# A change to a kernel

A Trainium2 kernel in raw Bass. Each change is traced through the code before it is run; then its result is given, and at the end why.

## The inputs

From the reference program:

~~~python
D_MODEL = 1024
BATCH = 1
SEQ = 256
DEPTH = 1
GRID_W = 64
CTX_LEN = 256
CHUNK = 128
RET_HEADS = 4
RET_DK = 128
RET_DV = 128
ML_HEADS = 4
ML_DH = 128
RET_W = RET_HEADS * RET_DK
RET_VW = RET_HEADS * RET_DV
ML_W = ML_HEADS * ML_DH
N_ML_GATES = 4 * ML_HEADS
FFN_HIDDEN = -((-8 * D_MODEL) // (3 * 256)) * 256
ROPE_BASE = 10000.0
EPS = 1e-6
IN_WIDTHS = (RET_W, RET_W, RET_VW, RET_VW, ML_W, ML_W, ML_W, ML_W, N_ML_GATES, D_MODEL, D_MODEL)
IN_COLS = sum(IN_WIDTHS)
DEPTH_2 = 2
NORM_EPS = 1e-6
NEG_INF = -1e30
A_HEADS = 8
A_KV_HEADS = 2
A_HEAD_DIM = 64
WINDOW = 128
A_BLOCK = 128
B_WIDTH = 512
B_GROUPS = 4
B_CHUNK = 128
C_HEADS = 8
C_Q_LORA = 384
C_KV_LORA = 256
C_NOPE = 64
C_ROPE = 32
C_V = 64
C_BLOCK = 128
D_WIDTH = 512
D_CONV = 3
N_EXPERTS = 16
EXPERT_FF = 1024
EC_FACTOR = 2
A_Q_W = A_HEADS * A_HEAD_DIM
A_KV_W = A_KV_HEADS * A_HEAD_DIM
EVEN_CTX_COLS = 2 * A_KV_W
EVEN_IN = EVEN_CTX_COLS + A_Q_W + 2 * B_WIDTH
EVEN_OUT = A_Q_W + B_WIDTH
def setup_inputs(seed=0):
    out = dict(first_inputs(seed))
    for name, value in second_inputs(seed + 1).items():
        if name != "x":
            out[name + "_2"] = value
    return out
def setup_inputs(seed=0):
    import zlib
    import numpy as np
    out = dict(_drawn_inputs(seed))
    spreads = {}
    factors = {'norm1_gain': 4.389,
     'norm2_gain': 7.098,
     'mod_b_2': 3.621,
     'norm2_g_2': 3.657,
     'ev_sink_2': 8.0,
     'ev_sgu_norm_g_2': 5.561,
     'ev_sgu_b_2': 2.891,
     'od_q_norm_g_2': 8.0,
     'od_w_uq_2': 2.916,
     'od_kv_norm_g_2': 8.0}
    for name, (base, spread) in spreads.items():
        noise = np.random.default_rng([zlib.crc32(name.encode()), seed]).standard_normal(out[name].shape)
        drawn = base * np.exp(spread * noise) if base else spread * noise
        out[name] = jnp.asarray(drawn.astype(out[name].dtype))
    for name, factor in factors.items():
        out[name] = (out[name] * factor).astype(out[name].dtype)
    return out
~~~

## The kernel

This version passes the check below. Parts that the changes do not touch are left out, as marked.

~~~python
from contextlib import ExitStack
import concourse.bass as bass
import numpy as np
from concourse import mybir
F32 = mybir.dt.float32
ACT = mybir.ActivationFunctionType
ALU = mybir.AluOpType
AX = mybir.AxisListType.X
P = 128
D = 1024
KD = D // P
N = 256
# ... lines 13 to 17 left out
EARLY, SLOTS = 6, 7
E = 16
CAP = 32
FF = 1024
# ... lines 22 to 25 left out
C_ID, C_LE, C_GE, C_ONE, C_SWAP, C_SEL, C_IOTA, C_PICK, C_RT, C_END = 0, 128, 256, 384, 512, 640, 644, 676, 680, 714
# ... lines 27 to 33 left out
def rope_table(per_head, heads):
    half = per_head // 2
# ... lines 36 to 41 left out
    assert cos.shape[0] == half
    return (np.tile(np.concatenate([cos, cos]), (heads, 1)),
            np.tile(np.concatenate([-sin, sin]), (heads, 1)))
def swap_matrix(size, per_head, start=0):
    m = np.zeros((P, P), np.float32)
    half = per_head // 2
    for i in range(start, size):
        o = (i - start) % per_head
        m[i + half if o < half else i - half, i] = 1.0
    return m
def shape_constants():
# ... lines 53 to 67 left out
    c[:, C_IOTA:C_IOTA + CAP] = np.arange(1, CAP + 1)
# ... lines 69 to 95 left out
def weight_blocks(w):
# ... lines 97 to 123 left out
        both = np.concatenate([w_f[:, FFN * s + 256 * b:FFN * s + 256 * b + 256] for s in range(2)], axis=1)
# ... lines 125 to 131 left out
    w8("eq", ev, 256, 512)
    w8("ew", ev, 1280, 512)
    w8("eu", ev, 768, 512)
    pairs = [64 * h + d for j in range(4) for h in (j, j + 4) for d in range(64)]
# ... lines 136 to 142 stand in the diff
    w8("ogb", od, 672, 512)
    w8("ukv", w["od_w_ukv_2"][0], 0, D)
    w8("uq", w["od_w_uq_2"][0], 0, 768)
    w8("ogc", od, 1184, 512)
# ... lines 147 to 153 stand in the diff
    for a in (w["exp_w1_2"], w["exp_w3_2"], w["exp_w2_2"]):
        parts.append(a.reshape(DEPTH2, E, 2, 4, P, FF).transpose(0, 1, 2, 4, 3, 5).reshape(DEPTH2, E, 2, P, 4 * FF))
    return np.stack(parts, axis=2).reshape(DEPTH2, E, 6, P, 4 * FF)
def vector_columns(w):
# ... lines 158 to 181 left out
def laid_out(w):
# ... lines 183 to 186 left out
    out["weights"] = np.concatenate([a.reshape(-1) for _, _, a in named_blocks if a is not None])
# ... lines 188 to 193 left out
class Jobs:
    def __init__(self, banks, filled, drained):
        self.banks, self.filled, self.drained = banks, filled, drained
        self.place, self.turns = {}, [0] * 8
        self.next_bank, self.next_late = 0, 4
    def new(self, job, late=False):
        assert job not in self.place, job
        if late:
# ... lines 202 to 204 left out
        self.turns[b] += 1
        self.place[job] = (b, self.turns[b])
        return self.turns[b]
    def at(self, job):
        return self.place[job]
    def bank(self, job):
        return self.banks[:, self.at(job)[0], :]
# ... lines 212 to 219 left out
    def is_drained(self, job):
        b, turn = self.at(job)
        return self.drained[b], turn
class Lane:
    def __init__(self, jobs, own, flag):
        self.jobs, self.own, self.flag = jobs, own, flag
# ... lines 226 to 237 left out
def two_blocks(nc, t, widths, out):
    with ExitStack() as ctx:
        def sb(name, cols):
            return ctx.enter_context(nc.sbuf_tensor(name, [P, cols], F32))
        semaphores = {}
        def flag(name):
            if name not in semaphores:
                semaphores[name] = ctx.enter_context(nc.semaphore(name))
            return semaphores[name]
# ... lines 247 to 263 left out
        banks = ctx.enter_context(nc.psum_tensor("banks", [P, 8, 512], F32))
        def carve(at, *shape):
            n = int(np.prod(shape))
            assert at + n <= 16384, (at, shape)
            v = arena[:, at:at + n]
            if len(shape) == 1:
                return v
            names = "abcd"[:len(shape)]
            return v.rearrange(f"p ({' '.join(names)}) -> p {' '.join(names)}",
                               **dict(zip(names[1:], shape[1:])))
        ident = const[:, C_ID:C_ID + P]
# ... lines 275 to 277 left out
        iota = const[:, C_IOTA:C_IOTA + CAP]
# ... lines 279 to 343 left out
        x_g = carve(14336, 512)
        x_gT = carve(14848, 512)
        x_sil = carve(15360, 512)
        sel_of = [hT[:].rearrange("p a b c -> p (a b c)")[:, 1024 * s:1024 * s + 1024]
                  .rearrange("p (c n) -> p c n", c=TC) for s in range(4)]
        def y_of(l, s, g):
            if g == 0:
                return hT[:].rearrange("p a b c -> p (a b c)")[:, 2048 * s + 1024:2048 * s + 2048]
            return carve(1024 * (2 - l) * (g - 1) + 1024 * s, D)
        def x_slots(l):
            return carve(0, E, KD, CAP * (2 - l))
        def gathered_four(l, s, quarter, k):
            return x_slots(l)[:, 4 * quarter:4 * quarter + 4, k, CAP * s:CAP * s + CAP]
        def late_work(l, e):
            streams = ((0, 1), (0,))[l]
# ... lines 359 to 365 stand in the diff
        mk = carve(14816, N)
        no = carve(15072, N)
        router_part = [carve(15360, N), carve(15616, N)]
# ... lines 369 to 377 left out
        index = {name: i for i, (name, _, _) in enumerate(blocks)}
        place, before, landed = {}, {}, {}
        beside = {"x0_2": SLOTS + 2, "x0_8": SLOTS, "x1_7": SLOTS, "x1_8": SLOTS + 1, "x1_9": SLOTS + 2}
        LAST_BLOCKS = [f"x{l}_{6 * E - 1}" for l in range(DEPTH2)]
        holder, turns = [None] * SLOTS, [0] * (SLOTS + 3)
        n = 0
        for name, _, _ in blocks:
            if name in beside:
                s = beside[name]
                turns[s] += s - SLOTS
            else:
                if name == "ekv":
                    n = EARLY
                s = n % (EARLY if index[name] < index["ekv"] else SLOTS)
# ... lines 392 to 394 left out
            turns[s] += name not in LAST_BLOCKS
            landed[name] = 16 * turns[s]
# ... lines 397 to 399 left out
        mod_order = list(MOD_STREAMS)
        filled = [flag(f"psum_filled_{b}") for b in range(8)]
        drained = [flag(f"psum_drained_{b}") for b in range(8)]
# ... lines 403 to 408 stand in the diff
            return ring[:, place[name], 0:4096 // width * width].rearrange("p (k n) -> p k n", n=width)
        def scattered(name):
            if name[1] == "0":
                return [carve(12288, 2048), flat(sel_of[1]), flat(sel_of[3])]
            return [carve(10240, 2048), carve(13312, 1024), phase[:, 0:1024]]
        def expert_rows(name):
            s = place[name]
            if s == SLOTS + 1:
                parts = [cT[:, 0:4, :], cT[:, 4:8, :], hT[:, 1, 0:4, :], hT[:, 1, 4:8, :]]
                return [flat(a) for a in parts]
            if s == SLOTS + 2:
                return [a[:, FF * i:FF * i + FF] for a in scattered(name) for i in range(a.shape[1] // FF)]
            base = carve(4096, 4096) if s == SLOTS else ring[:, s, :]
            return [base[:, FF * k:FF * k + FF] for k in range(4)]
# ... lines 423 to 436 left out
        def _(eng):
            mm = nc.tensor.matmul
            def used(name, job):
                last_job[name] = job
            def turn(job, pieces):
                o = jobs.bank(job)
                for at, src in pieces:
                    k = src.shape[0]
                    m = src.shape[1]
                    ins = nc.tensor.transpose(o[0:m, at:at + k], src, ident[0:k, 0:k])
                return ins
            def mod_rows(l, b):
                eng.wait_ge(*arrives(f"{l}{b}"))
# ... lines 450 to 454 left out
                for r in range(2):
                    for g in range(4):
                        k = 4 * r + g
                        ins = mm(o[32 * g:32 * g + 32, :], sil_c[:, k, :], w[:, k, :],
                                 start=(r == 0), stop=(r == 1), skip_group_check=True)
                ins.then_inc(*jobs.fills(job))
                used(f"{l}{b}", job)
            def mod_cols(l, b):
# ... lines 463 to 467 left out
                for c in range(4):
                    ins = mm(o[:, 2 * c:2 * c + 2], modrow[:, P * c:P * c + P], const[:, C_SEL:C_SEL + 2],
# ... lines 470 to 480 left out
            def sil_row(v):
                for half in range(2):
                    job = f"sil{v}{half}"
# ... lines 484 to 486 left out
                    for k in range(4):
                        ins = mm(o[:, P * k:P * k + P], sil_c[:, 4 * half + k, v:v + 1].broadcast_to((P, P)), ident,
                                 start=True, stop=True)
                    ins.then_inc(*jobs.fills(job))
            def sum_squares(tag, s):
# ... lines 492 to 494 left out
                for k in range(KD):
# ... lines 496 to 498 left out
                    ins = mm(o[:, 0:N], ones, hT[:, s, k, :], start=(k == 0), stop=(k == KD - 1))
# ... lines 500 to 503 left out
            def project(pieces, first=()):
                for j, (dst, terms) in enumerate(pieces):
                    for i, (a, b) in enumerate(terms):
# ... lines 507 to 509 left out
                        ins = mm(dst, a, b, start=(i == 0), stop=(i == len(terms) - 1))
# ... lines 511 to 524 left out
            for s in (1, 0):
# ... lines 526 to 530 left out
                for r in range(2):
                    for g in range(4):
                        k = 2 * g + r
                        ins = mm(o[32 * g:32 * g + 32, 0:N], mg_w[:, k, :], hT[:, s, k, :],
                                 start=(r == 0), stop=(r == 1), skip_group_check=True)
# ... lines 536 to 542 left out
            for n in ("rk", "rv", "mk", "mv"):
                eng.wait_ge(*arrives(n))
# ... lines 545 to 563 left out
                if n == "rk":
# ... lines 565 to 576 left out
                    mm(o[:, 0:64], mc[0:64, :].broadcast_to((64, P)), ident[0:64, 0:64], start=True, stop=True).then_inc(*jobs.fills("mc_rep"))
# ... lines 578 to 598 left out
            for n in ("rq", "mq", "rg", "mo"):
                eng.wait_ge(*arrives(n))
# ... lines 601 to 633 left out
            def branch_gate(b, a):
                eng.wait_ge(*arrives(f"bg{b}"))
# ... lines 636 to 695 left out
            eng.wait_ge(*arrives("r_up"))
            eng.wait_ge(*arrives("m_up"))
# ... lines 698 to 712 left out
            for b in range(2):
                eng.wait_ge(*arrives(f"wo{b}"))
# ... lines 715 to 725 left out
            for b in range(KF // 2):
                eng.wait_ge(*arrives(f"fi{b}"))
# ... lines 728 to 739 left out
            for b in range(KD):
                eng.wait_ge(*arrives(f"fo{b}"))
# ... lines 742 to 772 left out
            eng.wait_ge(*arrives("ekv"))
            even_kv(1)
            def conv_inputs(n, a):
                eng.wait_ge(*arrives(n))
# ... lines 777 to 792 left out
            def attention(tag, tiles, p, pT, scores, values):
                T = len(tiles)
                for i in range(T + PV_BEHIND):
                    if i < T:
# ... lines 797 to 801 left out
                        for y in range(2):
                            job = f"{tag}_s{i}{y}"
                            a, b = scores(s, c, j, y)
                            mm(jobs.bank(job)[:, 0:b.shape[-1]], a, b, start=True, stop=True).then_inc(*jobs.fills(job))
# ... lines 806 to 846 left out
            eng.wait_ge(*arrives("eq"))
# ... lines 848 to 863 left out
            for n in ("ew", "eu"):
                eng.wait_ge(*arrives(n))
# ... lines 866 to 878 left out
            def routing_bias(l, streams):
# ... lines 880 to 884 left out
                mm(jobs.bank(job)[:, 0:m], ones, bias_part[:, 0:m], start=True, stop=True).then_inc(*jobs.fills(job))
            def routing_round(l, streams, a):
                for s in streams:
# ... lines 888 to 893 left out
                    for j in range(2):
                        mm(o[32 * j:32 * j + 32, 0:N], router_w[:, 2 * a + j, :], (xT, cT)[s][:, 2 * a + j, :],
                           start=(a == 0), stop=(a == 3), skip_group_check=True)
                    for j in range(2):
                        ins = mm(o[64 + 32 * j:96 + 32 * j, 0:N], ones[:, 0:32], hT[:, s, 2 * a + j, :],
                                 start=(a == 0), stop=(a == 3), skip_group_check=True)
                    if a == 3:
                        ins.then_inc(*jobs.fills(job))
            def tokens_turned(l, s, c, a):
# ... lines 903 to 906 left out
                for j in range(4):
                    ins = mm(o[:, P * j:P * j + P], (xT, cT)[s][:, 4 * a + j, P * c:P * c + P], ident,
# ... lines 909 to 915 left out
            for b in range(2):
                eng.wait_ge(*arrives(f"eo{b}"))
                w = slot(f"eo{b}", 512)
                for a in range(4):
# ... lines 920 to 924 left out
                    for i, k in enumerate(order):
# ... lines 926 to 931 left out
                        ins = mm(o[:, :], w[:, k, P * a:P * a + P], e_cat[:, k, :], start=(i == 0), stop=(i == 7))
# ... lines 933 to 935 left out
                    if 4 * b + a in (2, 4, 6, 7):
                        routing_round(0, (0, 1), (2, 4, 6, 7).index(4 * b + a))
                used(f"eo{b}", job)
            def filler(o, n):
                for _ in range(n):
                    ins = mm(o, ones, const[:, 0:N], start=True, stop=True)
                return ins
            def routed(l, streams):
# ... lines 944 to 947 left out
                for s in streams:
                    eng.wait_ge(*jobs.is_drained(f"rl{l}{s}"))
                    for c in range(TC):
                        n = 17 * (2 * s + c)
                        ins = mm(o[:, n:n + 17], router_part[s][:, P * c:P * c + P],
                                 const[:, C_RT + 17 * s:C_RT + 17 * s + 17], start=True, stop=True)
                ins.then_inc(*jobs.fills(job))
                half = (3, 1)[l]
                token_tiles = [(s, c, a) for s in streams for c in range(TC) for a in range(2)]
                for s, c, a in token_tiles[:half]:
# ... lines 958 to 962 left out
                for s, c, a in token_tiles[half:]:
# ... lines 964 to 966 left out
                if l == 1:
                    filler(jobs.bank(f"fill{l}")[:, 0:N], 4)
# ... lines 969 to 972 left out
                filler(jobs.bank(f"fill{l}")[:, 0:N], 2).then_inc(*jobs.fills(f"fill{l}"))
# ... lines 974 to 981 left out
            def gather_four(l, s, quarter, a):
                job = f"gq{l}{s}{quarter}{a}"
                if quarter >= 2:
                    eng.wait_ge(flag("selection_rest"), l + 1)
                if jobs.new(job, late=(quarter >= 1 or a == 1)) > 1:
# ... lines 987 to 992 left out
            def gate_rows_turned(l, s, g):
                job = f"GT{l}{s}{g}"
                eng.wait_ge(flag("weighted"), sum(len(q) for q in ([0, 1], [0])[:l]) + s + 1)
                if jobs.new(job, late=True) > 1:
# ... lines 997 to 999 left out
            def combine(l, s, g, n, late):
                job = f"cb{l}{s}{g}{n}"
                if n == 0:
                    eng.wait_ge(flag("y_by_act"), E * l + 4 * g + 4)
                    eng.wait_ge(flag("y_by_dve"), E * l + 4 * g + 4)
                    eng.wait_ge(*jobs.is_drained(f"GT{l}{s}{g // 2 * 2}"))
                if jobs.new(job, late) > 1:
                    eng.wait_ge(*jobs.is_free(job))
                o = jobs.bank(job)
                project([(o[:, N * j:N * j + N],
                          [(y_of(l, s, g)[:, P * (2 * n + j):P * (2 * n + j) + P], GT[s][:, g, :])])
                         for j in range(2)]).then_inc(*jobs.fills(job))
            def experts(l, G):
                M = P // G
                W = FF // G
                streams = ((0, 1), (0,))[l]
                for b in range(4):
# ... lines 1017 to 1049 stand in the diff
                        elif kind == "gq":
# ... lines 1051 to 1063 stand in the diff
                                eng.wait_ge(flag(f"last_rows_{l}{k}"), 16)
                            for q in range(G):
                                ins = mm(banks[M * q:M * q + M, 3, 0:W], gT[:, kk % (W // P), kk // (W // P), :],
                                         w[k][:, W * q:W * q + W], start=(kk == 0), stop=(kk == 7),
# ... lines 1068 to 1074 stand in the diff
                    for n in range(4):
                        combine(l, s, 3, n, late=False)
                        if l == 0 and s == 0 and n == 1:
                            sum_squares("o1", 1)
# ... lines 1079 to 1081 left out
            eng.wait_ge(*arrives("ock"))
# ... lines 1083 to 1097 left out
            eng.wait_ge(*arrives("ocq"))
# ... lines 1099 to 1112 left out
            mm(o[64:96, 0:N], phase[64:96, M_SWAP + 64:M_SWAP + 96], o_kr[64:96, 0:N], start=True, stop=True).then_inc(*jobs.fills("osk"))
# ... lines 1114 to 1124 left out
            eng.wait_ge(*arrives("ukv"))
            w = slot("ukv", D)
            eng.wait_ge(flag("kv_normed"), 1)
            for a in range(4):
# ... lines 1129 to 1132 left out
                for j in range(2):
                    for z in range(2):
                        h = 2 * a + z
                        ins = mm(o[64 * z:64 * z + 64, :], w[:, j, P * h:P * h + 64], o_ckv[:, j, :],
                                 start=(j == 0), stop=(j == 1), skip_group_check=True)
# ... lines 1138 to 1146 left out
            eng.wait_ge(*arrives("uq"))
# ... lines 1148 to 1158 left out
            for a in range(4):
# ... lines 1160 to 1163 left out
                mm(o[0:96, :], phase[0:96, M_SWAP:M_SWAP + 96], o_q[0:96, 2 * a:2 * a + 2, :],
# ... lines 1165 to 1180 left out
            for b in range(2):
                eng.wait_ge(*arrives(f"oo{b}"))
# ... lines 1183 to 1200 left out
        def _(eng):
            def load(name):
                _, cols, src = blocks[index[name]]
                if name[0] == "x":
                    l, i = name[1:].split("_")
                    cols, src = 4096, t["experts"][int(l), int(i) // 6, int(i) % 6]
                s = place[name]
                if name in LAST_BLOCKS:
                    for k, rows in enumerate(expert_rows(name)):
# ... lines 1210 to 1223 left out
            def release(name):
                gone = before[name]
                if gone is None:
                    if place[name] == EARLY:
                        eng.wait_ge(flag("mods_summed"), len(mod_order))
                elif gone in mod_order:
                    eng.wait_ge(flag("mods_summed"), mod_order.index(gone) + 1)
# ... lines 1231 to 1237 stand in the diff
            eng.dma_start(vec[:], t["vectors"]).then_inc(flag("vectors_in"), 16)
            eng.dma_start(flat(cT[:]), t["ctx"]).then_inc(flag("ctx_in"), 16)
            eng.dma_start(flat(xT[:]), t["x"]).then_inc(flag("x_in"), 16)
            names = [name for name, _, _ in blocks]
# ... lines 1242 to 1283 left out
        def shift_of(L, which, c, k):
            return mod[:, L, KD * which + k, c:c + 1]
        x_junk = carve(15648, P)
        @block.scalar
        def _(eng):
            act = Lane(jobs, flag("act_done"), flag)
            A = nc.scalar.activation
            def mod_copy(l, b):
                eng.wait_ge(*jobs.is_filled(f"mod_{l}{b}"))
                o = jobs.bank(f"mod_{l}{b}")
                A(modrow, o[:, :], ACT.Copy).then_inc(*act.frees(f"mod_{l}{b}"))
# ... lines 1295 to 1307 left out
            def affine(s, L, c, which, hname):
                for k in range(KD // 2):
                    ins = A(hT[:, s, k, :], hT[:, s, k, :], ACT.Identity, scale=gainA[:, s, k:k + 1],
                            bias=shift_of(L, which, c, k))
                ins.then_inc(*act.raises(hname))
            def scale_shift(tag, s, L, c, which, hname):
                for a in range(4):
                    eng.wait_ge(flag(f"{tag}_divided{s}"), a + 1)
                    A(hT[:, s, 2 * a, :], hT[:, s, 2 * a, :], ACT.Identity, scale=gainA[:, s, 2 * a:2 * a + 1],
                      bias=shift_of(L, which, c, 2 * a)).then_inc(*act.raises(hname))
            eng.wait_ge(flag("small_set"), 1)
            eng.wait_ge(flag("vectors_in"), 16)
            for i, v in enumerate((V_C, V_CC, V_C2, V_CC2)):
                ins = A(sil_c[:, :, i], vec[:, v:v + KD], ACT.Silu)
# ... lines 1322 to 1334 left out
            A(mg_part[0], jobs.bank("gate_parts0")[:, 0:N], ACT.Copy).then_inc(*act.frees("gate_parts0"))
# ... lines 1336 to 1355 left out
            def turned_halves(n, a, o, scale):
                y = ret_swapped[n][:, a, :]
                A(y[0:64, :], o[64:128, :], ACT.Copy, scale=scale)
                A(y[64:128, :], o[0:64, :], ACT.Copy, scale=scale).then_inc(*act.raises(f"ret_swapped_{n}"))
            for n, dst in (("rk", rkT), ("rv", rv), ("mk", mkT), ("mv", mv)):
                for c in range(TC):
                    if n == "rv":
                        eng.wait_ge(*jobs.is_filled(f"c_rv{c}"))
                        o = jobs.bank(f"c_rv{c}")
                        A(vc_r[:, c, :], o[:, :], ACT.Copy).then_inc(*act.frees(f"c_rv{c}"))
                    if n == "mv":
                        eng.wait_ge(*jobs.is_filled(f"c_mv{c}"))
                        o = jobs.bank(f"c_mv{c}")
                        A(vc_m[:, c, :, 0:P], o[:, :].rearrange("p (h d) -> p h d", h=HEADS), ACT.Copy).then_inc(*act.frees(f"c_mv{c}"))
                for c in range(TC):
# ... lines 1371 to 1375 left out
                    if n[1] == "k":
                        A(flat(dst[:, 2 * c:2 * c + 2, :]), o[:, :], ACT.Copy, scale=HD_SCALE).then_inc(*act.frees(job))
                    elif n == "rv":
                        A(rv[:, c, :], o[:, :], ACT.Copy).then_inc(*act.frees(job))
                    else:
                        A(mv[:, c, :, 0:P], o[:, :].rearrange("p (h d) -> p h d", h=HEADS), ACT.Copy).then_inc(*act.frees(job))
# ... lines 1382 to 1389 left out
            for n, dst in (("rq", rqT), ("mq", mqT)):
                for c in range(TC):
# ... lines 1392 to 1396 left out
                    A(flat(dst[:, 2 * c:2 * c + 2, :]), o[:, :], ACT.Copy).then_inc(*act.frees(f"x_{n}{c}"))
            for c in range(TC):
                eng.wait_ge(*jobs.is_filled(f"x_rg{c}"))
                o = jobs.bank(f"x_rg{c}")
                A(rg[:, c, :], o[:, :], ACT.Silu).then_inc(*act.frees(f"x_rg{c}"))
# ... lines 1402 to 1414 left out
            def gate_copy(h):
                job = f"bg{h // 2}{h % 2}"
                eng.wait_ge(*jobs.is_filled(job))
                A(flat(sig_r[:, 2 * h:2 * h + 2, :]), jobs.bank(job)[:, :], ACT.Copy).then_inc(*act.frees(job))
# ... lines 1419 to 1465 left out
            for m in range(2):
                for a in range(2):
                    eng.wait_ge(*jobs.is_filled(f"yT{m}{a}"))
                    o = jobs.bank(f"yT{m}{a}")
                    A(flat(yT[:, 4 * m + 2 * a:4 * m + 2 * a + 2, :]), o[:, :], ACT.Copy).then_inc(*act.frees(f"yT{m}{a}"))
# ... lines 1471 to 1473 left out
            for b in range(KF // 2):
                for a in range(2):
# ... lines 1476 to 1480 left out
                    A(f_sil[:, j % 2, :], o[:, 0:N], ACT.Silu).then_inc(*act.raises("ffn_silu"))
# ... lines 1482 to 1487 left out
            def attention(tag, tiles, p, pT, scale, with_sink):
                T = len(tiles)
                for i in range(T + 2):
                    if i >= 2:
# ... lines 1492 to 1498 left out
                        for y in range(2):
                            job = f"{tag}_t{n}{y}"
                            eng.wait_ge(*jobs.is_filled(job))
                            A(pT[n % 2][:, y, 0:kc, :], jobs.bank(job)[:, 0:P * kc].rearrange("p (k n) -> p k n", n=P),
                              ACT.Copy).then_inc(*act.frees(job))
# ... lines 1504 to 1515 left out
                    if tag == "oa" and i in CONV_AT:
# ... lines 1517 to 1519 left out
                        A(flat(o_hh[:, 2 * a:2 * a + 2, :]), o[:, :], ACT.Copy).then_inc(*act.frees(f"{n}{a}"))
# ... lines 1521 to 1525 left out
            A(e_k, o[:, :], ACT.Copy).then_inc(*act.frees("e_k"))
            for j in range(4):
                eng.wait_ge(*jobs.is_filled(f"e_q{j}"))
                o = jobs.bank(f"e_q{j}")
                A(e_q[:, j, :], o[:, :], ACT.Copy).then_inc(*act.frees(f"e_q{j}"))
            eng.wait_ge(*act.last)
            for i in range(4):
                r, x = 32 * i, 32 * (i ^ 1)
                ins = A(e_swapped[r:r + 32, 0, :], e_k[x:x + 32, 0:N], ACT.Copy)
            ins.then_inc(*act.raises("even_swapped"))
            for a in range(2):
                for i in range(4):
                    r, x = 32 * i, 32 * (i ^ 1)
                    ins = A(e_swapped[r:r + 32, 2 * a + 1:2 * a + 3, :], e_q[x:x + 32, 2 * a:2 * a + 2, 0:N], ACT.Copy)
# ... lines 1540 to 1553 left out
            def routed(l, streams, residuals):
# ... lines 1555 to 1562 left out
                sums = jobs.bank(f"rt{l}")[:, 0:34 * ns].rearrange("p (g e) -> p g e", e=17)[:, :, 16]
                A(rms4[:, 0:2 * ns], sums, ACT.Sqrt, scale=1.0 / D, bias=eps).then_inc(*act.raises("std"))
# ... lines 1565 to 1568 left out
                for s in streams:
                    for c in range(TC):
                        for a in range(2):
                            job = f"th{l}{s}{c}{a}"
                            eng.wait_ge(*jobs.is_filled(job))
                            A(tokens_of[:, 2 * s + c, 512 * a:512 * a + 512], jobs.bank(job)[:, :], ACT.Copy,
                              scale=rstd4[:, 2 * s + c:2 * s + c + 1]).then_inc(*act.frees(job))
                eng.wait_ge(*jobs.is_filled(f"fill{l}"))
                A(small[:, 6:7], jobs.bank(f"fill{l}")[:, 0:1], ACT.Copy).then_inc(*act.frees(f"fill{l}"))
                for s in streams:
                    four_by_act(l, s, 0)
            def four_by_act(l, s, quarter):
                job = f"gq{l}{s}{quarter}1"
                eng.wait_ge(*jobs.is_filled(job))
                o = jobs.bank(job)
                for j in range(4):
                    k = 4 + j
                    ins = A(gathered_four(l, s, quarter, k), o[:, P * j:P * j + P].rearrange("p (e m) -> p e m", e=4),
                            ACT.Identity, scale=gainA[:, s, k:k + 1], bias=shift_of(1 + l, 3, s, k))
                ins.then_inc(*act.frees(job))
# ... lines 1589 to 1613 stand in the diff
            squares(1, cT, [[f"cb013{n}"] for n in range(4)])
            squares(0, xT, [[f"cb003{n}"] for n in range(4)])
            stds("o1", 1)
            stds("o1", 0)
            for s in (1, 0):
                scale_shift("o1", s, 2, s, 0, f"h5_{s}")
            for j in range(2):
                eng.wait_ge(*jobs.is_filled(f"ock{j}"))
                o = jobs.bank(f"ock{j}")
                A(o_ckv[:, j, :], o[:, :], ACT.Copy).then_inc(*act.frees(f"ock{j}"))
            eng.wait_ge(*jobs.is_filled("okr"))
            o = jobs.bank("okr")
            A(o_kr[64:96, :], o[64:96, :], ACT.Copy).then_inc(*act.frees("okr"))
            eng.wait_ge(*act.last)
            A(o_sq[:], o_ckv[:], ACT.Square).then_inc(*act.raises("sq_kv"))
            for j in range(3):
                eng.wait_ge(*jobs.is_filled(f"ocq{j}"))
                o = jobs.bank(f"ocq{j}")
                A(o_cq[:, j, :], o[:, 0:N], ACT.Copy).then_inc(*act.frees(f"ocq{j}"))
            for a in range(2):
                eng.wait_ge(*jobs.is_filled(f"ogb{a}"))
                o = jobs.bank(f"ogb{a}")
                A(flat(o_gb[:, 2 * a:2 * a + 2, :]), o[:, :], ACT.Copy).then_inc(*act.frees(f"ogb{a}"))
# ... lines 1637 to 1646 left out
            for a in range(4):
                eng.wait_ge(*jobs.is_filled(f"ok{a}"))
                o = jobs.bank(f"ok{a}")
                A(o_k[0:64, 2 * a, :], o[0:64, :], ACT.Copy).then_inc(*act.steps())
                A(o_k[0:64, 2 * a + 1, :], o[64:128, :], ACT.Copy).then_inc(*act.frees(f"ok{a}"))
            for c in range(4):
                eng.wait_ge(*jobs.is_filled(f"ov{c}"))
                o = jobs.bank(f"ov{c}")
                A(o_v[:, c, :], o[:, :], ACT.Copy).then_inc(*act.frees(f"ov{c}"))
            for a in range(4):
                eng.wait_ge(*jobs.is_filled(f"oq{a}"))
                o = jobs.bank(f"oq{a}")
                A(flat(o_q[0:96, 2 * a:2 * a + 2, :]), o[0:96, :], ACT.Copy).then_inc(*act.frees(f"oq{a}"))
            for a in range(2):
                eng.wait_ge(*jobs.is_filled(f"ogc{a}"))
                o = jobs.bank(f"ogc{a}")
                A(flat(o_gc[:, 2 * a:2 * a + 2, :]), o[:, :], ACT.Copy).then_inc(*act.frees(f"ogc{a}"))
# ... lines 1664 to 1671 left out
        def _(eng):
# ... lines 1673 to 1683 left out
            def sil_rows_copied(v):
                for half in range(2):
                    job = f"sil{v}{half}"
                    eng.wait_ge(*jobs.is_filled(job))
                    V.tensor_copy(sil_rows[v][:, 512 * half:512 * half + 512], jobs.bank(job)[:, :]).then_inc(*dve.frees(job))
            def mod_sum(l, b):
# ... lines 1690 to 1692 left out
                eng.wait_ge(*arrives(name))
# ... lines 1694 to 1709 left out
            def gains(s, L, c, which, gain):
                eng.wait_ge(*dve.last)
                STT(gainA[:, s, :], mod[:, L, KD * which:KD * which + KD, c], 1.0, vec[:, gain:gain + KD], ALU.add, ALU.mult).then_inc(*dve.steps())
# ... lines 1713 to 1730 left out
            def affine(s, L, c, which, hname):
                eng.wait_ge(*dve.last)
                for k in range(KD // 2, KD):
                    ins = TS(hT[:, s, k, :], hT[:, s, k, :], gainA[:, s, k:k + 1], shift_of(L, which, c, k),
                             ALU.mult, ALU.add)
                ins.then_inc(*dve.raises(hname))
            def scale_shift(tag, s, src, L, which, hname):
# ... lines 1738 to 1799 left out
            def gate_rows(s, which):
# ... lines 1801 to 1814 left out
                eng.wait_ge(flag("log1p"), 2 + which)
# ... lines 1816 to 2162 left out
            def routed(l, streams):
# ... lines 2164 to 2197 left out
                for r in range(CAP // 8):
# ... lines 2199 to 2211 left out
                turned = jobs.bank(f"mk{l}")
                def selected(s, half, c):
                    S = sel_of[2 * s][:, c, 256 * half:256 * half + 256].rearrange("p (e m) -> p e m", m=CAP)
                    at = 48 * c + 32 * s + 8 * half
                    return TT(S, over(iota, 8), columns(turned[:, at:at + 8], CAP), ALU.is_equal)
# ... lines 2217 to 2227 left out
            def weighted(l, streams):
                for s in streams:
                    for c in range(TC):
                        S = sel_of[2 * s][:, c, :].rearrange("p (e m) -> p e m", e=E)
                        G = sel_of[2 * s + 1][:, c, :].rearrange("p (e m) -> p e m", e=E)
                        ins = TT(G, S, columns(affp[:, c, 32 * s:32 * s + E], CAP), ALU.mult)
                    ins.then_inc(*dve.raises("weighted"))
            def four_by_dve(l, s, quarter):
                job = f"gq{l}{s}{quarter}0"
# ... lines 2237 to 2242 left out
            def combined(l, s, g, n):
                if g > 0:
                    eng.wait_ge(*jobs.is_drained(f"cb{l}{s}{g - 1}{n}"))
                residual(f"cb{l}{s}{g}{n}", (xT, cT)[s], 2 * n, 1 + l, 5, s)
# ... lines 2247 to 2260 stand in the diff
                    for kind, s, *rest in late_work(l, e):
                        if kind == "GT":
                            job = f"GT{l}{s}{rest[0]}"
                            eng.wait_ge(*jobs.is_filled(job))
                            o = jobs.bank(job)
                            V.tensor_copy(flat(GT[s][:, rest[0]:rest[0] + 2, :]), o[:, :]).then_inc(*dve.frees(job))
                        elif kind == "cb":
                            combined(l, s, *rest)
# ... lines 2269 to 2281 stand in the diff
                        combined(l, s, 3, n)
            routed(0, (0, 1))
            experts(0, 2)
            for s in range(2):
# ... lines 2286 to 2336 left out
        def _(eng):
            pool = Lane(jobs, flag("pool_done"), flag)
            G = nc.gpsimd
# ... lines 2340 to 2443 left out
~~~

## The check

Each version is built for the chip and then run in the instruction-level simulator with its race detector on. The run must end, and the outputs must be finite and agree with the reference within bounds. A version can fail by a data race, a semaphore race, a deadlock, NaN or inf, wrong values, a read of memory that it has not written, or a refusal by the build. The simulator fills memory that was never written with NaN and refuses most reads of bytes that still belong to an earlier tile.

## Change 1, to the kernel above

~~~diff
--- before.py
+++ after.py
@@ -136,7 +136,11 @@
     eo = np.concatenate([w["ev_w_out_2"][0][pairs], w["ev_w_out_2"][0][512:]])
     for b in range(2):
         w8(f"eo{b}", eo, 512 * b, 512)
-    out += [(f"x0_{i}", None, None) for i in range(6 * E)]
+    turns = [(0, j) for j in range(4)]
+    for e in range(1, E):
+        turns += [(e, j) for j in range(4)] + [(e - 1, 4), (e - 1, 5)]
+    turns += [(E - 1, 4), (E - 1, 5)]
+    out += [(f"x0_{6 * e + j}", None, None) for e, j in turns]
     od = w["od_w_in_2"][0]
     w8("ock", od, 0, 288)
     w8("ocq", od, 288, 384)
@@ -147,7 +151,7 @@
     w8("ohh", od, 1696, 512)
     for b in range(2):
         w8(f"oo{b}", w["od_w_out_2"][0], 512 * b, 512)
-    out += [(f"x1_{i}", None, None) for i in range(6 * E)]
+    out += [(f"x1_{6 * e + j}", None, None) for e, j in turns]
     return out
 def expert_blocks(w):
     parts = []
@@ -359,7 +363,9 @@
             turned = [("GT", s, g) for s in streams for g in (0, 2)] if e == 0 else []
             quarter = [("gq", s, e // 4 + 1, a) for s in streams for a in range(2)]
             gathers = quarter[e % 4:e % 4 + 1] if e < 12 else []
-            return turned + gathers + ([("cb", s, e // 4 - 1, e % 4) for s in streams] if e >= 4 else [])
+            sums = [("cb", s, g, n) for g in range(3) for n in range(4) if min(4 * g + 5 + n, E - 1) == e
+                    for s in streams]
+            return turned + gathers + sums
         logit = carve(14336, 64)
         affp = carve(14464, TC, 48)
         aw = carve(14560, N)
@@ -403,6 +409,14 @@
         jobs = Jobs(banks, filled, drained)
         arrived = [flag(f"weights_in_slot_{s}") for s in range(SLOTS + 3)]
         XJ = 7
+        expert_steps = [(0, j) for j in (1, 2, 3, 4)]
+        for e in range(1, E):
+            expert_steps += [(e, 1), (e, 2), (e - 1, 5), (e, 3), (e, 4), (e - 1, 6), (e - 1, 7)]
+        expert_steps[-1:] = [(E - 1, 5), (E - 2, 7), (E - 1, 6), (E - 1, 7)]
+        def expert_at(l, e, step):
+            return XJ * E * l + expert_steps.index((e, step)) + 1
+        def turned_home(l, e):
+            return carve(3072 * (2 - l), 512) if e == E - 1 else x_gT
         def arrives(name):
             return arrived[place[name]], landed[name]
         def slot(name, width):
@@ -1017,33 +1031,35 @@
                     eng.wait_ge(drained[b], jobs.turns[b])
                 for s in streams:
                     eng.wait_ge(*jobs.is_drained(f"gq{l}{s}00"))
-                for e in range(E):
-                    n = E * l + e + 1
-                    def stage_in(which):
-                        for half in range(2):
-                            j = 2 * which + half
-                            name = f"x{l}_{6 * e + j}"
-                            if name not in LAST_BLOCKS:
-                                eng.wait_ge(*arrives(name))
-                            yield half, expert_rows(name)
-                    if e in (4, 8, 12):
-                        for s in streams:
-                            for a in range(2):
-                                eng.wait_ge(*jobs.is_drained(f"gq{l}{s}{e // 4}{a}"))
+                def blocks_of(e, which):
+                    for half in range(2):
+                        j = 2 * which + half
+                        name = f"x{l}_{6 * e + j}"
+                        if name not in LAST_BLOCKS:
+                            eng.wait_ge(*arrives(name))
+                        yield half, expert_rows(name)
+                def widened(e, which):
                     xc = x_slots(l)[:, e]
-                    for which in range(2):
-                        for half, w in stage_in(which):
-                            if e + which == 0 and half == 1:
-                                for s in streams:
-                                    eng.wait_ge(*jobs.is_drained(f"gq{l}{s}01"))
-                            for k in range(4):
-                                for q in range(G):
-                                    ins = mm(banks[M * q:M * q + M, which, 0:W], xc[:, 4 * half + k, :],
-                                             w[k][:, W * q:W * q + W], start=(half == 0 and k == 0),
-                                             stop=(half == 1 and k == 3), skip_group_check=True)
-                            ins.then_inc(flag("experts_pe"), 1)
-                            if l == 1 and e >= E - 3 and 2 * which + half < 3:
-                                filler(banks[:, 2, N:2 * N], 5)
+                    if e > 0 and which == 0:
+                        eng.wait_ge(flag("expert_silu"), E * l + e)
+                    for half, w in blocks_of(e, which):
+                        if e + which == 0 and half == 1:
+                            for s in streams:
+                                eng.wait_ge(*jobs.is_drained(f"gq{l}{s}01"))
+                        for k in range(4):
+                            for q in range(G):
+                                ins = mm(banks[M * q:M * q + M, which, 0:W], xc[:, 4 * half + k, :],
+                                         w[k][:, W * q:W * q + W], start=(half == 0 and k == 0),
+                                         stop=(half == 1 and k == 3), skip_group_check=True)
+                        ins.then_inc(flag("experts_pe"), 1)
+                        if l == 1 and e >= E - 3:
+                            filler(banks[:, 3, N:2 * N], 5)
+                def gated_turned(e):
+                    eng.wait_ge(flag("expert_gated"), E * l + e + 1)
+                    for j in range(W // P):
+                        ins = nc.tensor.transpose(banks[:, 2, P * j:P * j + P], x_g[:, P * j:P * j + P], ident)
+                    ins.then_inc(flag("experts_pe"), 1)
+                def late(e):
                     for kind, s, *rest in late_work(l, e):
                         if kind == "GT":
                             gate_rows_turned(l, s, *rest)
@@ -1051,13 +1067,15 @@
                             gather_four(l, s, *rest)
                         else:
                             combine(l, s, *rest, late=True)
-                    eng.wait_ge(flag("expert_gated"), n)
-                    for j in range(W // P):
-                        ins = nc.tensor.transpose(banks[:, 2, P * j:P * j + P], x_g[:, P * j:P * j + P], ident)
-                    ins.then_inc(flag("experts_pe"), 1)
-                    eng.wait_ge(flag("expert_gatedT"), n)
-                    gT = x_gT[:, 0:W].rearrange("p (j q m) -> p j q m", q=G, m=M)
-                    for half, w in stage_in(2):
+                def narrowed(e):
+                    eng.wait_ge(flag("expert_gatedT"), E * l + e + 1)
+                    if e > 0:
+                        eng.wait_ge(flag("y_by_act"), E * l + e)
+                        eng.wait_ge(flag("y_by_dve"), E * l + e)
+                    gT = turned_home(l, e)[:, 0:W].rearrange("p (j q m) -> p j q m", q=G, m=M)
+                    for half, w in blocks_of(e, 2):
+                        if e == E - 2 and half == 1:
+                            gated_turned(E - 1)
                         for k in range(4):
                             kk = 4 * half + k
                             if e == E - 1 and half == 1:
@@ -1068,7 +1086,20 @@
                                          skip_group_check=True)
                         ins.then_inc(flag("experts_pe"), 1)
                         if l == 1 and e >= E - 3 and (e < E - 1 or half == 0):
-                            filler(banks[:, 2, N:2 * N], 5 if e < E - 1 else 3)
+                            filler(banks[:, 0, N:2 * N], 5 if e < E - 1 else 3)
+                for e in range(E):
+                    if e in (4, 8, 12):
+                        for s in streams:
+                            for a in range(2):
+                                eng.wait_ge(*jobs.is_drained(f"gq{l}{s}{e // 4}{a}"))
+                    widened(e, 0)
+                    if e > 0:
+                        gated_turned(e - 1)
+                    widened(e, 1)
+                    late(e)
+                    if e > 0:
+                        narrowed(e - 1)
+                narrowed(E - 1)
                 for b in range(4, 8):
                     eng.wait_ge(drained[b], jobs.turns[b])
                 for s in streams[::-1]:
@@ -1231,7 +1262,7 @@
                 elif gone[0] == "x":
                     l, i = gone[1:].split("_")
                     done = (1, 2, 3, 4, 6, 7)[int(i) % 6]
-                    eng.wait_ge(flag("experts_pe"), XJ * (E * int(l) + int(i) // 6) + done)
+                    eng.wait_ge(flag("experts_pe"), expert_at(int(l), int(i) // 6, done))
                 else:
                     eng.wait_ge(*jobs.is_filled(last_job[gone]))
             eng.dma_start(const[:], t["const_all"]).then_inc(flag("consts_in"), 16)
@@ -1589,25 +1620,36 @@
             def experts(l, G):
                 W = FF // G
                 streams = ((0, 1), (0,))[l]
-                for e in range(E):
-                    n, g, i = XJ * (E * l + e), e // 4, e % 4
-                    eng.wait_ge(flag("experts_pe"), n + 2)
-                    A(x_sil[:, 0:W], banks[:, 0, 0:W], ACT.Silu).then_inc(flag("expert_silu"), 1)
-                    for kind, s, *rest in late_work(l, e):
-                        if kind == "gq" and rest[1] == 1:
-                            four_by_act(l, s, rest[0])
-                    eng.wait_ge(flag("experts_pe"), n + 5)
-                    A(x_gT[:, 0:W], banks[:, 2, 0:W], ACT.Copy).then_inc(flag("expert_gatedT"), 1)
+                def turned_by_act(e):
+                    eng.wait_ge(flag("experts_pe"), expert_at(l, e, 5))
+                    A(turned_home(l, e)[:, 0:W], banks[:, 2, 0:W], ACT.Copy).then_inc(flag("expert_gatedT"), 1)
+                def y_by_act(e):
+                    g, i = e // 4, e % 4
                     if e == 0:
                         for s in streams:
                             eng.wait_ge(*jobs.is_filled(f"GT{l}{s}2"))
-                    eng.wait_ge(flag("experts_pe"), n + 7)
+                    eng.wait_ge(flag("experts_pe"), expert_at(l, e, 7))
                     for q in range(G // 2):
                         ins = A(y_of(l, 0, g)[CAP * i:CAP * i + CAP, W * q:W * q + W],
                                 banks[P // G * q:P // G * q + CAP, 3, 0:W], ACT.Copy)
                     if G == 2:
                         ins = A(y_of(l, 1, g)[CAP * i:CAP * i + CAP, 0:W], banks[32:64, 3, 0:W], ACT.Copy)
                     ins.then_inc(flag("y_by_act"), 1)
+                for e in range(E):
+                    eng.wait_ge(flag("experts_pe"), expert_at(l, e, 2))
+                    if e > 0:
+                        eng.wait_ge(flag("expert_gated"), E * l + e)
+                    A(x_sil[:, 0:W], banks[:, 0, 0:W], ACT.Silu).then_inc(flag("expert_silu"), 1)
+                    if e > 0:
+                        turned_by_act(e - 1)
+                    for kind, s, *rest in late_work(l, e):
+                        if kind == "gq" and rest[1] == 1:
+                            four_by_act(l, s, rest[0])
+                    if e == E - 1:
+                        turned_by_act(e)
+                    if e > 0:
+                        y_by_act(e - 1)
+                y_by_act(E - 1)
                 act.last = (flag("y_by_act"), E * (l + 1))
             routed(0, (0, 1), [[f"eo{2 * a}", f"eo{2 * a + 1}"] for a in range(4)])
             experts(0, 2)
@@ -2247,14 +2289,22 @@
             def experts(l, G):
                 W = FF // G
                 streams = ((0, 1), (0,))[l]
+                def y_by_dve(e):
+                    g, i = e // 4, e % 4
+                    eng.wait_ge(flag("experts_pe"), expert_at(l, e, 7))
+                    for q in range(G // 2, G):
+                        ins = V.tensor_copy(y_of(l, 0, g)[CAP * i:CAP * i + CAP, W * q:W * q + W],
+                                            banks[P // G * q:P // G * q + CAP, 3, 0:W])
+                    if G == 2:
+                        ins = V.tensor_copy(y_of(l, 1, g)[CAP * i:CAP * i + CAP, W:2 * W], banks[96:128, 3, 0:W])
+                    ins.then_inc(flag("y_by_dve"), 1)
                 for e in range(E):
-                    n, g, i = XJ * (E * l + e), e // 4, e % 4
                     if e == 0:
-                        eng.wait_ge(flag("experts_pe"), n + 3)
+                        eng.wait_ge(flag("experts_pe"), expert_at(l, e, 3))
                         eng.wait_ge(*dve.last)
                         weighted(l, streams)
                     eng.wait_ge(flag("expert_silu"), E * l + e + 1)
-                    eng.wait_ge(flag("experts_pe"), n + 4)
+                    eng.wait_ge(flag("experts_pe"), expert_at(l, e, 4))
                     if e == 0:
                         eng.wait_ge(*dve.last)
                     TT(x_g[:, 0:W], x_sil[:, 0:W], banks[:, 1, 0:W], ALU.mult).then_inc(flag("expert_gated"), 1)
@@ -2269,13 +2319,9 @@
                         elif kind == "gq":
                             if rest[1] == 0:
                                 four_by_dve(l, s, rest[0])
-                    eng.wait_ge(flag("experts_pe"), n + 7)
-                    for q in range(G // 2, G):
-                        ins = V.tensor_copy(y_of(l, 0, g)[CAP * i:CAP * i + CAP, W * q:W * q + W],
-                                            banks[P // G * q:P // G * q + CAP, 3, 0:W])
-                    if G == 2:
-                        ins = V.tensor_copy(y_of(l, 1, g)[CAP * i:CAP * i + CAP, W:2 * W], banks[96:128, 3, 0:W])
-                    ins.then_inc(flag("y_by_dve"), 1)
+                    if e > 0:
+                        y_by_dve(e - 1)
+                y_by_dve(E - 1)
                 dve.last = (flag("y_by_dve"), E * (l + 1))
                 for s in streams[::-1]:
                     for n in range(4):
~~~

### Trace

1. The hunks, in order.
- Hunks 1, 2: weight blocks of both layers load in the order `turns`; ring slots, `before`, `landed` follow it.
- Hunk 3: `late_work` moves `cb` of (g, n) to e = min(4g+5+n, 15).
- Hunk 4: adds `expert_steps`, `expert_at` (values of `experts_pe`), `turned_home` (arena 6144 for l=0, 3072 for l=1, last expert only).
- Hunks 5 to 7: PE loop pipelined; new waits on `expert_silu`, `y_by_act`, `y_by_dve`; fillers move from bank 2 to banks 3 and 0; `narrowed(14)` calls `gated_turned(15)`.
- Hunk 8: `release` uses `expert_at`.
- Hunks 9 to 11: ACT and DVE loops reordered; y copies lag one expert.

2. Does `expert_steps` match PE's increments? PE: e=0 gives (0,1)..(0,4), values 1 to 4. e=1 gives (1,1)=5, (1,2)=6, (0,5)=7, (1,3)=8, (1,4)=9, (0,6)=10, (0,7)=11. At e=15: (15,1),(15,2),(14,5),(15,3),(15,4),(14,6), then (15,5) from inside `narrowed(14)`, (14,7), (15,6), (15,7). The list has 4+105-1+4 = 112 = XJ·E entries in that order. `gated_turned(15)` is called once, since the loop calls it only for e-1 ≤ 14. The counts agree.

3. Load order and `beside`. The order is x_0..3, 6..9, 4, 5, 12..15, 10, 11, which is PE's order of use. From `x0_1` on, `release` of a ring slot waits for a block seven ring places earlier, which PE uses earlier, so no cycle forms. For l=1, `x1_9` sits in `scattered`: arena 10240–12288, 13312–14336 and `phase[:, 0:1024]`; `x1_8` in cT and `hT[:, 1]`; `x1_7` at 4096–8192. `y_of(1,0,0)` is hT flat 1024–2048, `sel_of[1]` (gates of stream 0), outside `hT[:, 1]` (flat 2048–4096). For l=0, `x0_8` at arena 4096–8192 overlaps `x_slots(0)` experts 8–15 (512 columns each). Its read is step (1,3), in `widened(1,1)`. The first gather into those experts is quarter 2, e=4, filled by PE later than that read. `x0_2` uses `sel_of[1]`, `sel_of[3]`, read at step (0,3), and `weighted` still waits for value 3. When the `beside` loads are issued lies in left-out lines.

4. Bank 0. `widened(e,0)` waits `expert_silu` ≥ El+e, the Silu of e-1 that reads bank 0. The Silu of e waits step (e,2) and `expert_gated` ≥ El+e, so `x_sil` is no longer read by TT(e-1). Both directions are closed.

5. Bank 1. `widened(e,1)` overwrites what TT(e-1) reads; it follows `gated_turned(e-1)`, which waits `expert_gated` ≥ El+e. TT(e) waits (e,4). For `x_g`: TT(e) overwrites what the transposes of e-1 read, step (e-1,5), which lies before (e,4) in the count. TT(15) is read by `gated_turned(15)` after the wait for El+16.

6. Bank 2 and `x_gT`. `gated_turned(e-1)` at trip e overwrites bank 2, last read by `turned_by_act(e-2)`; `narrowed(e-2)` at trip e-1 waited `expert_gatedT` ≥ El+e-1, that very copy. `gated_turned(15)` follows the wait in `narrowed(14)` for El+15, the copy of 14. ACT writes `x_gT` for e-1 after (e-1,5), which comes after (e-2,7), the last read of the previous content. For 15 the copy could overlap `narrowed(14)` half 1, which is why it goes to `turned_home`.

7. Is `turned_home(l,15)` free? l=0: 6144–6656 is `x_slots(0)` expert 12, last read at (12,4), long before (15,5). `y_of(0,s,g)` covers 0–2048 for g=1, 2048–4096 for g=2, 4096–6144 for g=3; no overlap. l=1: 3072–3584, slots of 256 columns, experts 12 and 13; `y_of(1,0,g)` ends at 3072; experts 14, 15 start at 3584. ACT writes W columns and `narrowed(15)` reads the same W after `expert_gatedT` ≥ El+16. y writes against slots: y of e=12, l=0, writes 4096–6144 (experts 8–11) after (12,7), past their reads.

8. Bank 3. `narrowed(e)` waits both y flags ≥ El+e, so the copies of e-1 are complete. Both ACT and DVE read bank 3 after (e,7): with G=2 ACT reads partitions 0–63 and DVE 64–127, different quadrants, which the Trainium skill's page "PSUM — Partial Sum Buffer" states may be accessed together.

9. The filler in `widened`: `filler(banks[:, 3, N:2 * N], 5)` for l=1, e ≥ 13, after every half. The call `experts(1, G)` is left out; the shapes give M = 32 = CAP, so G=4, W=256. The filler writes all 128 partitions of bank 3, columns 256–511, with `start=True`. At e=13: the previous trip ended with `narrowed(11)`, raising (11,7). ACT's `y_by_act(11)` and DVE's `y_by_dve(11)` then read `banks[.., 3, 0:256]`. PE goes on to `widened(13,0)`: it waits `expert_silu` ≥ 16+13=29, the Silu of 12, which ACT issues before `y_by_act(11)` in trip 12, and `arrives("x1_78")`. Neither covers the y copies. After 16 matmuls the filler writes bank 3. The wait on `y_by_act` ≥ 28 and `y_by_dve` ≥ 28 comes only in `narrowed(12)`, later in this trip. So PE's write and the ACT and DVE reads of bank 3 are unordered. The bytes are disjoint (0–255 against 256–511), but the same skill page states that two engines in one bank × quadrant collide even on disjoint columns. The same holds at e=14 and e=15. In the old code the first filler went to bank 2 after its reader was known complete through `expert_gatedT`.

10. The later fillers of that trip. The one after half 1 of `which`=0 has no further wait on the readers. Those in `widened(e,1)` follow `expert_gated` ≥ El+e, TT(e-1), which DVE also issues before `y_by_dve(e-2)`; still unordered. Accumulation bits are unharmed: `narrowed` restarts bank 3 with `start=(kk == 0)` and no bank-3 filler falls inside its group.

11. The filler in `narrowed`: bank 0, columns 256–511, for e ≥ 13. `narrowed(13)` runs in trip 14, after the wait `expert_gatedT` ≥ 30, raised by `turned_by_act(13)`, issued on ACT after Silu(14). ACT's queue is strict FIFO by the PSUM page; that is the only link to the Silu's read of bank 0, with no semaphore on the Silu itself. `narrowed(14)`'s filler after half 0 has the same link to Silu(15). A lesser suspicion than step 9.

12. Deadlock in late work? `combine` with n=0 at e=4g+5 waits y flags ≥ El+4g+4, y of 4g+3, produced after `narrowed(4g+3)` in trip 4g+4. ACT and DVE reach it in their trip 4g+4. For g=2: n=0 at 13, n=1 at 14, n=2 and 3 at 15. In trip 15 DVE's `combined` waits on fills that PE issues in `late(15)` before `narrowed(14)`; `y_by_dve(13)` came in trip 14. ACT's `turned_by_act(15)` waits (15,5), needing TT(15), which needs only Silu(15) and (15,4); `y_by_act(14)` follows and is needed first by `narrowed(15)`. With l=0, e=15 has four late jobs for banks 4–7; reuse waits `is_free`, drained by DVE in an earlier trip. The late bank choice is left out. No cycle shows.

13. Weighing. Counts, buffers and the deadlock question close. The open fault is step 9: in layer 1, experts 13 to 15, the filler matmuls write bank 3 with no order against the ACT and DVE copies out of that bank. The lack of order holds on every schedule. The verdict rests on the check counting a PSUM bank conflict as a race; a purely byte-wise view would let it pass. The forecast is a data race on bank 3.

Verdict before the run: it fails with a data race (chance of passing: 30 in 100).

### Result

The version failed with a data race.

~~~text
PsumBankConflict: PSUM bank conflict (core 0): PE WRITE(banks) and the earlier Activation READ(banks) both use PSUM bank 3, partitions 0-31, and nothing orders them: the earlier instruction is Activation instruction #570 and engine PE is only synchronized with Activation instructions through #569.
Prior Instruction I-8327 : ACT Activation wait:S[experts_pe]>=200 out=[dt.float32@arena_set+1573888:[[16384, 32], [1, 256]]] in=[dt.float32@banks_set+1536:[[4096, 32], [1, 256]], 0, 1, 0] func=ActivationFunctionType.Copy 
Current Instruction I-6097 :  PE Matmult out=[dt.float32@banks_set+1792:[[4096, 128], [1, 256]]] in=[dt.float32@const_set:[[714, 128], [1, 256]], dt.float32@const_set+384:[[714, 128], [1, 128]]] start_tensor_calc=True stop_tensor_calc=True tile_size=(128, 128) tile_position=(0, 0) 
~~~

## Trying a fix

Step 9 found this. `I-8327`, ACT instruction #570 waiting for 112 + 88 = 200, is the copy of `y_by_act(11)`; `I-6097` is the bank 3 filler of `widened(13, 0)`. Both y flags must reach `E * l + e - 1` before each such filler.

~~~diff
--- before.py
+++ after.py
@@ -1054,4 +1054,6 @@
                         ins.then_inc(flag("experts_pe"), 1)
                         if l == 1 and e >= E - 3:
+                            eng.wait_ge(flag("y_by_act"), E * l + e - 1)
+                            eng.wait_ge(flag("y_by_dve"), E * l + e - 1)
                             filler(banks[:, 3, N:2 * N], 5)
                 def gated_turned(e):
~~~

Counts 28, 29 and 30 cover the copies of experts 11, 12 and 13, which need only matmuls and late jobs PE issued one trip earlier, so no cycle forms. `narrowed(e - 1)` already waits for the same counts. The bank 0 filler follows `expert_gatedT`, raised after the Silu on ACT. The remaining risk is a fault later in layer 1, likely in left-out loads, that this one hid. Chance of passing: 85 in 100.

The patched version passed the check.

The run confirms that waiting for both y flags before the bank 3 filler removes the conflict, and the check finds no second fault behind it. The message names only the ACT read; that the wait on `y_by_dve` is needed too rests on the code. It does not prove the patched version on a chip, where it was not run. The patch cures the fault. It gives up the overlap of these fillers with the lagging y copies. For `which == 0`, bank 2 would also serve without a wait, as its reader `turned_by_act(e - 2)` was awaited in `narrowed(e - 2)`.

## Why change 1 failed

The rule comes from the Trainium skill's page "PSUM — Partial Sum Buffer": accesses of two engines to one bank × quadrant need an order, even on disjoint columns. Before the change the fillers went to bank 2, whose last ACT read PE had already awaited through `expert_gatedT`.

On a chip, an overlap would raise `PSUM_COLLISION` and could corrupt the y copies, by that page (not run).

The trace in hindsight. Step 9 decided it. One claim of step 9 is false: the wait for 28 does not come only in `narrowed(12)`. `late(13)` calls `combine` with g = 2 and n = 0, which already waits for `y_by_act` and `y_by_dve` ≥ 28, as step 12 implies. That wait too stands after the fillers of `widened(13, 0)` and `widened(13, 1)`, so the conclusion holds. G=4 in step 9 was inferred because the call `experts(1, G)` is left out; the 256-column read confirms it. Steps 3 and 12 rested partly on left-out lines. The doubt in step 13 is settled: the check counts a bank conflict on disjoint columns. The suspicion in step 11 did not show as a fault: the patched version keeps the bank 0 fillers as they were and passes. The wait on the later ACT copy covers the Silu before it in the same queue. Step 11 is false where it says that there is no semaphore on the Silu itself: the Silu raises `expert_silu`, but PE does not wait for the count of that Silu before the fillers of `narrowed(13)` and `narrowed(14)`.

To carry over. When a filler matmul moves to another PSUM bank, or a pipelined loop makes the readers of a bank lag, find the wait on PE that covers the last ACT and DVE access to that bank × quadrant before the matmul that writes it; disjoint columns give no protection.
